# A change to a kernel

A Trainium2 kernel in raw Bass. Each change is traced through the code before it is run; then its result is given, and at the end why.

## The inputs

From the reference program:

~~~python
D_MODEL = 1024
BATCH = 1
SEQ = 2048
DEPTH = 1
D_MIX = D_MODEL
POOL_WINDOWS = (2, 4, 8, 16)
N_POOL_GROUPS = len(POOL_WINDOWS)
POOL_WIDTH = D_MIX // 4
POOL_GROUP = POOL_WIDTH // N_POOL_GROUPS
DIFF_WIDTH = D_MIX // 2
DIFF_HEAD_DIM = 64
DIFF_HEADS = DIFF_WIDTH // (2 * DIFF_HEAD_DIM)
SB_WIDTH = D_MIX - POOL_WIDTH - DIFF_WIDTH
SB_HEAD_DIM = 64
SB_HEADS = SB_WIDTH // SB_HEAD_DIM
D_IN = POOL_WIDTH + 3 * DIFF_WIDTH + 3 * SB_WIDTH
D_FF = -(-(8 * D_MODEL) // (3 * 256)) * 256
Q_BLOCK = 128
EPS = 1e-6
_first_inputs = first_inputs
_narrow_inputs = first_inputs
CHUNK = 128
MIX_WIDTH = D_MODEL
GMLP_WIDTH = MIX_WIDTH // 2
GMLP_GROUP_DIM = 128
N_GMLP_GROUPS = GMLP_WIDTH // GMLP_GROUP_DIM
RET_WIDTH = MIX_WIDTH - GMLP_WIDTH
RET_HEAD_DIM = 128
N_RET_HEADS = RET_WIDTH // RET_HEAD_DIM
ROPE_THETA = 10000.0
PROJ_SIZES = [GMLP_WIDTH, GMLP_WIDTH, GMLP_WIDTH, RET_WIDTH, RET_WIDTH, RET_WIDTH, RET_WIDTH]
PROJ_WIDTH = sum(PROJ_SIZES)
def setup_inputs(seed=0):
    out = dict(first_inputs(seed))
    for name, value in second_inputs(seed + 1).items():
        if name != "x":
            out[name + "_2"] = value
    return out
def setup_inputs(seed=0):
    import zlib
    import numpy as np
    out = dict(_drawn_inputs(seed))
    spreads = {}
    factors = {'lam_q1': 8.0, 'g_pre_2': 2.8, 'ret_gn_g_2': 2.67}
    for name, (base, spread) in spreads.items():
        noise = np.random.default_rng([zlib.crc32(name.encode()), seed]).standard_normal(out[name].shape)
        drawn = base * np.exp(spread * noise) if base else spread * noise
        out[name] = __import__('jax').numpy.asarray(drawn.astype(out[name].dtype))
    for name, factor in factors.items():
        out[name] = (out[name] * factor).astype(out[name].dtype)
    return out
~~~

## The kernel

This version passes the check below. Parts that the changes do not touch are left out, as marked.

~~~python
import itertools
import math
from collections import deque
from contextlib import ExitStack
import numpy as np
import concourse.bass as bass
from concourse import mybir
F32 = mybir.dt.float32
FR = mybir.dt.float32r
I32 = mybir.dt.int32
BF = mybir.dt.bfloat16
ACT = mybir.ActivationFunctionType
ALU = mybir.AluOpType
AX = mybir.AxisListType.X
S = 2048
# ... lines 16 to 22 left out
NG = 11
# ... lines 24 to 65 left out
    def inc(self, name, event, by=1):
        if name not in self.sems:
            self.sems[name] = self.ctx.enter_context(self.nc.semaphore(name))
        self.count[name] = self.count.get(name, 0) + by
        self.at[event] = (name, self.count[name])
        return self.sems[name], by
# ... lines 72 to 80 left out
        self.engine, self.sig, self.seen = engine, sig, {}
    def wait_ge(self, *event):
        if isinstance(self.engine, Counting):
            return
        name, value = self.sig.at[event]
        if self.seen.get(name, 0) < value:
            self.engine.wait_ge(self.sig.sems[name], value)
            self.seen[name] = value
class Ring:
    def __init__(self, n, held=()):
        self.held = [()] * n
# ... lines 92 to 94 left out
    def take(self, *freed):
        i = self.n % len(self.held)
        self.n += 1
        before, self.held[i] = self.held[i], freed
        return i, before
# ... lines 100 to 133 left out
def order_of_work():
    steps = []
    do = steps.append
# ... lines 137 to 142 left out
    def rstd(stream, key, n, c0, width, after, src="ss"):
        do(("rstd", key, n, c0, width, tuple(after), src, tuple(used_rstd[stream])))
        del used_rstd[stream][:]
    used_rstd = {"proj": [], "att": []}
    def projections():
        bank = Ring(4)
        staged = Ring(4)
        mm = {"n": 0}
        late = []
        puts = []
        def put_later(step):
            if puts:
                do(puts.pop(0))
            if step:
                puts.append(step)
        def after(us, *steps):
            chores.append((spent["proj"] + us, steps))
# ... lines 160 to 162 left out
        def flush(held=0):
            while late:
                late.pop(0)(held)
# ... lines 166 to 177 left out
            w = wt["used"]
            while wt["split"] < 2 * w + 2:
                split_half()
            wt["used"] += 1
            if ahead:
                split_half()
            return w
        def turn_round(rd, g, made, kind, free, evr=None, held=0, kps=range(4)):
# ... lines 186 to 192 stand in the diff
                do(("turn_x", rd, g, (2 * kp, 2 * kp + 1), b, before, made, kind, free, evs))
        def norm_scale(nm, c, g, engines, after=()):
            rstd("proj", (nm, c, g), 2, 2 * g, 1024, [("sq", nm, c, t) for t in (2 * g, 2 * g + 1)])
            for t in (2 * g, 2 * g + 1):
                do(("scale", nm, c, t, engines[t], (("rstd", nm, c, g),) + tuple(after)))
                used_rstd["proj"].append(("xs", nm, c, t))
        def scaled(nm, c, g):
            return tuple(("xs", nm, c, t) for t in (2 * g, 2 * g + 1))
        def f_block(w, rd, first, done):
            banks = []
            for f in range(2):
                u = unit()
                b, before = bank.take(done("frees", f, u, None))
                banks.append((u, b))
# ... lines 207 to 225 left out
        def t_block(ws, rd, dones, ahead=None, parts=(range(8),)):
            for g in range(2):
                if g:
                    flush()
                for w, done in zip(ws, dones):
                    u = unit()
                    b, before = bank.take(done("frees", g, u, None))
# ... lines 233 to 283 left out
        big_free = {0: (), 1: ()}
# ... lines 285 to 290 left out
        for c in range(NC):
# ... lines 292 to 346 left out
            big_free = {0: (("mm", us[0]),), 1: (("mm", us[1]),)}
# ... lines 348 to 354 left out
        rows_free = (("gps",),)
# ... lines 356 to 358 left out
        for c in range(NC):
            rd = ("y", c)
            if c == 0:
                turn_round(rd, 0, (("y", c, 0),), "y", big_free[0])
            late.append(lambda held, rd=rd, free=big_free[1]: turn_round(rd, 1, (("y", c, 1),), "y", free, None, held))
            rd2 = ("n2", c)
            def added(i):
                def done(what, g, u, b):
# ... lines 367 to 369 left out
                    if i == 3:
                        for t in (2 * g, 2 * g + 1):
                            do(("square", "n2", c, t, "xh", "xs", t, (("res", u), ("xp", rd, g, 7))))
                        norm_scale("n2", c, g, MIXED)
                        big_free[g] = (("mm", u),)
                return done
            yield from t_block([next_weights(False), next_weights(False)], rd, [added(0), added(1)])
            yield from t_block([next_weights(False), next_weights(False)], rd, [added(2), added(3)],
                               lambda kps: turn_round(rd2, 0, scaled("n2", c, 0), "n2", big_free[0], kps=kps))
            late.append(lambda held, free=big_free[1]: turn_round(rd2, 1, scaled("n2", c, 1), "n2", free, None, held))
            junk_last = gb_free
            at_free = [gb_free, gb_free]
            gates = {s: (("xp", rd2, 1, 7),) for s in range(4)}
            made = {}
            def fed(t, u):
                nonlocal junk_last
                free = tuple(e for h in gates.values() for e in h)
                do(("weigh_row", c, t, (("res", u),) + free))
                do(("square", "fin", c, t, "xh", "junk", t, (("res", u),) + junk_last))
                do(("square", "pre", c, t, "xs", "junk", 4 + t, (("yw", c, t), ("sq", "fin", c, t))))
                junk_last = (("sq", "pre", c, t),)
                if t % 2:
                    gg = t // 2
                    do(("rstd_pair", c, gg, tuple(used_rstd["proj"])))
                    used_rstd["proj"] = []
# ... lines 395 to 402 stand in the diff
                        ends = i == len(gs) - 1
                        for t in (2 * h, 2 * h + 1):
                            for n in range(2):
                                if i == 0:
                                    u = unit()
                                    banks.append((u,) + bank.take(("res", u)))
                                u, b, before = banks[2 * (t % 2) + n]
                                do(("gemm_d", u, w, t, n, b, before if i == 0 else (), made[g], g % 2, i == 0, ends))
                                if ends:
                                    do(("add_out", c, u, b, t, 512 * n, 512))
                                if ends and g == NG - 1 and 2 * t + n > 4:
                                    turn_first((2 * t + n - 5,))
                                yield 1.4
                            if ends and g == NG - 1 and h == 0:
                                fed(t, u)
                            if ends and t > 1 or len(gs) == 1 and t == 1:
                                split_half()
                        if h:
                            wslot[w % 2] = (("mm" if ends else "part", u),)
                            at_free[g % 2] = wslot[w % 2]
                            if not ends:
                                split_half()
                            elif g == NG - 1:
                                turn_first((3,))
                                for t in (2, 3):
                                    fed(t, banks[2 * (t % 2) + 1][0])
            def turn_first(kps):
                turn_round(("pre", c), 0, scaled("pre", c, 0), "pre", big_free[0], evr, kps=kps)
            evr = Ring(8)
            downs = []
            for kind, g in ffn_order():
                if kind == "g":
                    w = next_weights()
                    held = []
                    def done(what, f, u, b):
                        if what == "frees":
                            return ("sg", u)
                        held.append((u, b))
                        if f:
                            s = 2 * (g % 2)
                            do(("gate", c, held, s, gates[s] + gates[s + 1]))
                    yield from f_block(w, rd2, g == 0, done)
                elif kind == "u":
                    w = next_weights()
                    made[g] = ()
                    def done(what, f, u, b):
# ... lines 449 to 451 left out
                        do(("up", c, u, b, s, f, held[f][0], g % 2, at_free[g % 2]))
                        gates[s] = (("ah", u), ("al", u))
                        made[g] += (("ah", u), ("al", u))
                    yield from f_block(w, rd2, False, done)
                    if g == NG - 1:
                        big_free = {0: (("mm", mm["n"] - 1),), 1: (("mm", mm["n"] - 1),)}
                        do(("load_row", "final_norm_g", c, rows_free))
                else:
                    downs.append(g)
                    if g % 2 == 0:
# ... lines 462 to 476 stand in the diff
            turns, keys = Ring(1, all4.held[2:3]), Ring(1, all4.held[3:4])
            small_first = None
            yb_after = None
            ystores = []
            grow = Ring(2)
            pending = deque()
            tmp_after = ret_after = ()
# ... lines 484 to 487 left out
            def take_row(which, g, read):
                row, before = grow.take(read)
                do(("load_grow", which, c, g, row, before))
                return row
            def store(made, c0):
# ... lines 493 to 495 left out
                ystores.append(("yu", c, c0))
                stored.append(made)
            def gmlp_norm(p, gi, buf, tok):
                g = 2 * p + gi
                row = take_row("gmlp", g, ("gv", c, g))
                def norm():
                    do(("gmlp_stats", c, g, buf, tok))
                    rstd("proj", ("gm", c, g), 4, 4, 1.0, [("ag", "gmlp", c, g)], "mv")
                    do(("gmlp_norm", c, g, buf, row))
                    used_rstd["proj"].append(("gv", c, g))
                return norm
            def gmlp_mix(p, gi, buf):
                def mix():
                    b, before = turns.take(("gmx", c, 2 * p + gi))
                    do(("gmlp_mix", c, 2 * p + gi, buf, before))
                return mix
            def gmlp_out(p, gi, buf, gbuf, tok):
                def out():
                    do(("gmlp_out", c, 2 * p + gi, gi, buf, gbuf, tok, yb_after))
                    store(("gy", c, 2 * p + gi), 256 * p + 128 * gi)
                    pb_held[buf] = pb_held[gbuf] = (("gy", c, 2 * p + gi),)
# ... lines 517 to 534 left out
            def ret_steps(h, bufs, toks):
# ... lines 536 to 543 left out
                row = take_row("ret", h, ("rn", c, h))
# ... lines 545 to 556 left out
            def turn_y2(g, i, b, before):
                ks = ((0, 1), (4, 5), (6, 7), (2, 3))[i]
# ... lines 559 to 641 left out
            bank = Ring(4, bank.held + turns.held + keys.held)
# ... lines 643 to 668 left out
            rows_free = (("fy", c, 3),)
            pace[0] = 1.0
            gb_free = tuple(("out", c, t) for t in range(4)) + (("sq", "out", c, 3),)
    def attention():
# ... lines 673 to 703 left out
        def finish_head(c, j):
# ... lines 705 to 708 left out
            def scale():
# ... lines 710 to 715 left out
        def in_halves(n, fn, first=False):
# ... lines 717 to 826 left out
    proj, att = projections(), attention()
    spent = {"proj": 0.0, "att": 0.0, "paced": 0.0}
    pace = [1.0]
# ... lines 830 to 857 left out
        if start is None and kv_first and 0 in proj_done:
# ... lines 859 to 864 left out
def build(nc, I, const, out, scr):
    with ExitStack() as ctx:
# ... lines 867 to 869 left out
        XH = sbt("XH", 4096)
        XS = sbt("XS", 4096)
# ... lines 872 to 876 left out
        ROW = sbt("ROW", 1024)
# ... lines 878 to 890 left out
        PS = [ctx.enter_context(nc.psum_tensor(f"PS{i}", [128, 512], F32)) for i in range(8)]
        def smc(a, n):
            return SM[:, a:a + n]
        G1C, G2C, GPC = smc(0, 8), smc(8, 8), smc(16, 8)
        SHC, SCC = smc(24, 8), smc(32, 8)
# ... lines 896 to 898 left out
        SS, RV, RT = smc(64, 16), smc(80, 16), smc(96, 16)
        RSTD = smc(112, 16)
# ... lines 901 to 917 left out
        xh = XH[:, :].rearrange("p (t d) -> p t d", t=4)
        xs = XS[:, :].rearrange("p (t d) -> p t d", t=4)
# ... lines 920 to 939 left out
        QS, KS, VS, US, YS, GP, GWS = scr["QS"], scr["KS"], scr["VS"], scr["US"], scr["YS"], scr["GP"], scr["GWS"]
# ... lines 941 to 943 left out
        def ev(i):
            return GB[:, 2048 + 256 * i:2048 + 256 * i + 256]
# ... lines 946 to 997 left out
        inc, landed = sig.inc, sig.landed
        def tensor_program(pe):
# ... lines 1000 to 1004 left out
            def gemm_f(u, w, f, part, ks, b, before, rd):
# ... lines 1006 to 1010 left out
                for k in ks:
                    on.wait_ge("w_lo", 2 * w + k // 4)
                    for g in ((0, 1) if part is None else (part,)):
                        on.wait_ge("xh", rd, g, k)
                        on.wait_ge("xl", rd, g, k)
# ... lines 1016 to 1018 left out
            def gemm_t(u, w, g, v, ks, b, before, rd):
# ... lines 1020 to 1023 left out
                for k in ks:
                    on.wait_ge("w_lo", 2 * w + k // 4)
                    on.wait_ge("xh", rd, g, k)
                    on.wait_ge("xl", rd, g, k)
# ... lines 1028 to 1041 left out
            def turn_x(rd, g, ks, b, before, made, kind, free, evs):
# ... lines 1043 to 1045 left out
                for i, k in enumerate(ks):
                    for t in range(2):
                        if kind == "y2":
                            src = y2_tile(2 * g + t)[:, 128 * k:128 * k + 128]
                        elif kind == "y2g":
                            src = pbv(evs[k - 2])[:, 2 * g + t, 0:128]
                        else:
                            src = xs[:, 2 * g + t, 128 * k:128 * k + 128]
                        m = pe.transpose(PS[b][:, 256 * i + 128 * t:256 * i + 128 * t + 128], src, ident)
                m.then_inc(*inc("x_turned", ("xp", rd, g, ks[-1])))
# ... lines 1056 to 1074 left out
            def turn_p(x, r, w, p, made, bbefore):
# ... lines 1076 to 1078 left out
                src = probs(p)
# ... lines 1080 to 1082 left out
            def pv(c, x, r, j, qt, kb, w, s, vs, en, first, last, o_before):
# ... lines 1084 to 1089 left out
                hi, lo = turned(s)
# ... lines 1091 to 1115 left out
            def make_gw(g, b, before):
# ... lines 1117 to 1121 left out
            def gmlp_mix(c, g, B, before):
# ... lines 1123 to 1168 left out
        def scalar_program(act):
# ... lines 1170 to 1176 left out
            def split_w(n, slot_free):
                hi, _ = wf(n // 2)
# ... lines 1179 to 1182 left out
                act.activation(hi[:, 1024 * i:1024 * i + 1024], rawp(n), ACT.Copy).then_inc(*inc("w_hi", ("w_hi", n)))
            def square(nm, c, t, src, to, col, after):
                for e in after:
                    on.wait_ge(*e)
                dst = junk if to == "junk" else xs[:, t, :]
                if nm == "out" and t:
                    on.wait_ge("sq", nm, c, t - 1)
                act.activation(dst, {"xh": xh, "xs": xs, "o": og}[src][:, t, :], ACT.Square,
                               accum_out=SS[:, col:col + 1]).then_inc(*inc("squared", ("sq", nm, c, t)))
            def rstd_pair(c, g, used):
                v, r = pair(RV, g), pair(RSTD, g)
                on.wait_ge("var", "pre", c, g)
                for e in used:
                    on.wait_ge(*e)
                act.activation(r, v, ACT.Ln).then_inc(*inc("norm_log", ("lnv", "pre", c, g)))
                on.wait_ge("lnv", "pre", c, g)
                act.activation(r, r, ACT.Exp, scale=-0.5).then_inc(*inc("norm_log", ("y0", "pre", c, g)))
            def rstd(key, n, c0, width, after, src, used):
                v, r = RV[:, c0:c0 + n], RSTD[:, c0:c0 + n]
                on.wait_ge("var", *key)
                for e in used:
                    on.wait_ge(*e)
                act.activation(r, v, ACT.Ln).then_inc(*inc("norm_log", ("lnv",) + key))
                on.wait_ge("lnv", *key)
                act.activation(r, r, ACT.Exp, scale=-0.5).then_inc(*inc("norm_log", ("y0",) + key))
            def scale(nm, c, t, engine, after):
# ... lines 1209 to 1211 left out
                    on.wait_ge(*e)
                on.wait_ge("sq", nm, c, t)
                src, r = (xs, pre_col(t)) if nm == "pre" else (xh, RSTD[:, t:t + 1])
                act.activation(xs[:, t, :], src[:, t, :], ACT.Identity, scale=r).then_inc(*inc("scaled_a", ("xs", nm, c, t)))
            def turn_x(rd, g, ks, b, before, made, kind, free, evs):
                for e in free:
                    on.wait_ge(*e)
                for i, k in enumerate(ks):
# ... lines 1220 to 1227 stand in the diff
                            m = act.activation(hi, src, ACT.Copy)
                        else:
                            on.wait_ge("first")
                            if rd[0] != "n1":
                                on.wait_ge("const")
                            if kind == "y":
                                on.wait_ge("dgc")
                            m = act.activation(hi, src, ACT.Identity, scale=scale_col(kind, k))
                    m.then_inc(*inc("x_hi", ("xh", rd, g, k)))
            def store_qk(c, u, kind, b, s, sbefore, ft):
# ... lines 1238 to 1240 left out
                act.activation(stage(s)[0], PS[b][:, :], ACT.Identity,
                               scale=0.125 if kind == "q" else 1.0).then_inc(*inc("qkv_hi", ("qh", u)))
            def store_v(c, u, b, s, sbefore, ft, g):
# ... lines 1244 to 1246 left out
                act.activation(stage(s)[0], PS[b][:, :], ACT.Copy).then_inc(*inc("qkv_hi", ("qh", u)))
# ... lines 1248 to 1250 left out
            def put_qk(c, u, kind, s, ft):
                on.wait_ge("qh", u)
                on.wait_ge("ql", u)
                for a, src in enumerate(stage(s)):
                    for r in range(2):
                        rows = src[64 * r:64 * r + 64, :].bitcast(F32)
# ... lines 1257 to 1261 left out
            def put_v(c, u, s, ft, g):
                on.wait_ge("qh", u)
                on.wait_ge("ql", u)
                for a, src in enumerate(stage(s)):
                    for f in range(2):
                        view = src.rearrange("p (u n) -> p u n", u=2)[:, :, 128 * f:128 * f + 128]
                        act.dma_start(VS[ft + f, c, :, 2 * g:2 * g + 2, a, :], view.bitcast(F32)).then_inc(*landed(f"s_st{s}", ("qst", u)))
            def soft_exp(x, r, m, kb, w, b, s, before, m_after):
# ... lines 1270 to 1273 left out
                act.activation(probs(s)[:, 0:w], PS[4 + b][:, 0:w], ACT.Exp, bias=nm, accum_out=sm).then_inc(*inc("p_exp", ("ex", x, r)))
            def soft_factors(c, g, m, nk, x):
                nm, sm, f = [a.rearrange("p (r c) -> p r c", r=2)[:, :, 0:nk] for a in norm_cols(m, 0, 8)]
                on.wait_ge("gm", c, g)
                for r in range(2):
                    act.activation(f[:, r, :], nm[:, r, :], ACT.Exp, scale=-1.0,
                                   bias=SC2[:, 4 * m + r:4 * m + r + 1]).then_inc(*inc("p_factor", ("gf", c, g, r)))
            def split_p(x, r, w, s, sbefore):
# ... lines 1282 to 1284 left out
                act.activation(turned(s)[0][:, 0:w], PS[6][:, 0:w], ACT.Copy).then_inc(*inc("p_hi", ("th", x, r)))
            def sb_logs(x, r, w, b, a_, before):
# ... lines 1287 to 1292 left out
                act.activation(a, a, ACT.Exp, scale=-1.0).then_inc(*inc("sb_log", ("sex", x, r)))
                on.wait_ge("sex", x, r)
                act.activation(a, a, ACT.Ln, bias=1.0).then_inc(*inc("sb_log", ("sln", x, r)))
# ... lines 1296 to 1319 left out
            def up(c, u, b, s, f, gu, a, at_free):
# ... lines 1321 to 1323 left out
                act.activation(at[a][:, 0, f, :], gated(s), ACT.Copy).then_inc(*inc("act_hi", ("ah", u)))
# ... lines 1325 to 1329 left out
            def rotary_tables(c):
# ... lines 1331 to 1333 left out
                act.activation(cosf, cosf, ACT.Sin, scale=0.5).then_inc(*inc("sines", ("sn", c, 1)))
                act.preload_act_table_set(EXP_LN)
            def take_p(u, b, buf, g, after):
# ... lines 1337 to 1339 left out
                act.activation(pbv(buf)[:, 2 * g:2 * g + 2, :], two(b), ACT.Copy).then_inc(*inc("p_taken", ("pc", u)))
# ... lines 1341 to 1346 left out
            def ret_gate(c, h, B, made):
                gs = pbv(B)[:, :, 128:256]
                for e in made:
                    on.wait_ge(*e)
                act.activation(gs, gs, ACT.Silu).then_inc(*inc("mix_gate", ("rg", c, h)))
                act.preload_act_table_set(EXP_LN)
            def ret_turn(c, h, B, before, read):
# ... lines 1354 to 1356 left out
                act.activation(qT, PS[2][:, :], ACT.Copy).then_inc(*inc("ret_qk", ("rq", c, h)))
                act.activation(kT, PS[3][:, :], ACT.Copy).then_inc(*inc("ret_qk", ("rk", c, h)))
            def take_o(c, u, b, g, n0, after):
# ... lines 1360 to 1362 left out
                act.activation(og[:, 2 * g:2 * g + 2, n0:n0 + 256], two(b), ACT.Copy).then_inc(*inc("o_taken", ("oc", u)))
# ... lines 1364 to 1370 left out
        def vector_program(dve):
# ... lines 1372 to 1390 left out
            def rstd(key, n, c0, width, after, src, used):
# ... lines 1392 to 1394 left out
                s = MV.rearrange("p (c a) -> p c a", a=2)[:, :, 1] if src == "mv" else SS[:, c0:c0 + n]
                dve.tensor_scalar(v, s, 1.0 / width, EPS, ALU.mult, ALU.add).then_inc(*inc("norm_step", ("var",) + key))
                on.wait_ge("y0", *key)
                dve.tensor_tensor(t, r, r, ALU.mult).then_inc(*inc("norm_step", ("y1",) + key))
                on.wait_ge("y1", *key)
                dve.tensor_tensor(t, t, v, ALU.mult).then_inc(*inc("norm_step", ("y2",) + key))
                on.wait_ge("y2", *key)
                dve.tensor_scalar(t, t, -0.5, 1.5, ALU.mult, ALU.add).then_inc(*inc("norm_step", ("y3",) + key))
                on.wait_ge("y3", *key)
                dve.tensor_tensor(r, r, t, ALU.mult).then_inc(*inc("norm_step", ("rstd",) + key))
            def scale(nm, c, t, engine, after):
# ... lines 1406 to 1410 left out
                src, r = (xs, pre_col(t)) if nm == "pre" else (xh, RSTD[:, t:t + 1])
                dve.tensor_scalar(xs[:, t, :], src[:, t, :], r, None, ALU.mult).then_inc(*inc("scaled_v", ("xs", nm, c, t)))
            def weigh_row(c, t, after):
                for e in after:
                    on.wait_ge(*e)
                on.wait_ge("row", "final_norm_g", c)
                dve.tensor_tensor(xs[:, t, :], xh[:, t, :], ROW[:, :], ALU.mult).then_inc(*inc("row_weighed", ("yw", c, t)))
            def rstd_pair(c, g, used):
                key = ("pre", c, g)
                v, r, t_ = pair(RV, g), pair(RSTD, g), pair(RT, g)
                s1, s2 = SS[:, 2 * g:2 * g + 2], SS[:, 4 + 2 * g:6 + 2 * g]
                v1, v2 = RV[:, 2 * g:2 * g + 2], RV[:, 4 + 2 * g:6 + 2 * g]
                tv = RT[:, 4 + 2 * g:6 + 2 * g]
                on.wait_ge("sq", "pre", c, 2 * g + 1)
                dve.tensor_scalar(v1, s1, 1.0 / 1024, EPS, ALU.mult, ALU.add).then_inc(*inc("norm_step", ("v1",) + key))
                dve.tensor_scalar(tv, s2, 1.0 / 1024, None, ALU.mult).then_inc(*inc("norm_step", ("v2",) + key))
                on.wait_ge("v2", *key)
                dve.scalar_tensor_tensor(v2, v1, EPS, tv, ALU.mult, ALU.add).then_inc(*inc("norm_step", ("var",) + key))
                on.wait_ge("y0", *key)
                dve.tensor_tensor(t_, r, r, ALU.mult).then_inc(*inc("norm_step", ("y1",) + key))
                on.wait_ge("y1", *key)
                dve.tensor_tensor(t_, t_, v, ALU.mult).then_inc(*inc("norm_step", ("y2",) + key))
                on.wait_ge("y2", *key)
# ... lines 1434 to 1439 stand in the diff
                if kind == "pre":
                    on.wait_ge("xp", rd, g, ks[-1])
                    on.wait_ge("mod")
                    for i, k in enumerate(ks):
                        for e in evs[i][1]:
                            on.wait_ge(*e)
                        dve.tensor_scalar(ev(evs[i][0]), PS[b][:, 256 * i:256 * i + 256], GPC[:, k:k + 1], SHC[:, k:k + 1], ALU.mult,
                                          ALU.add).then_inc(*inc("x_out", ("xe", rd, g, k)))
                    on.wait_ge("xh", rd, g, ks[1])
                    on.wait_ge("xe", rd, g, ks[1])
                    dve.tensor_tensor(los[1], ev(evs[1][0]), his[1], ALU.subtract).then_inc(*inc("x_lo", ("xl", rd, g, ks[1])))
                    return
                on.wait_ge("xh", rd, g, ks[-1])
                for i, k in enumerate(ks):
                    src = PS[b][:, 256 * i:256 * i + 256]
                    if kind in ("y2", "y2g"):
                        m = dve.tensor_tensor(los[i], src, his[i], ALU.subtract)
                    else:
                        m = dve.scalar_tensor_tensor(los[i], src, scale_col(kind, k), his[i], ALU.mult, ALU.subtract)
                    m.then_inc(*inc("x_lo", ("xl", rd, g, k)))
# ... lines 1460 to 1464 left out
            def store_qk(c, u, kind, b, s, sbefore, ft):
                hi, lo = stage(s)
                on.wait_ge("qh", u)
                dve.scalar_tensor_tensor(lo, PS[b][:, :], 0.125 if kind == "q" else 1.0, hi.bitcast(F32), ALU.mult,
                                         ALU.subtract).then_inc(*inc("qkv_lo", ("ql", u)))
            def store_v(c, u, b, s, sbefore, ft, g):
                hi, lo = stage(s)
                on.wait_ge("qh", u)
                dve.tensor_tensor(lo, PS[b][:, :], hi.bitcast(F32), ALU.subtract).then_inc(*inc("qkv_lo", ("ql", u)))
            def pool_load(c, u_stored, free):
                for e in free:
                    on.wait_ge(*e)
                dve.memset(pw, 0.0).then_inc(*inc("pool_step", ("pwz", c)))
            def pool_sums(c, f):
# ... lines 1479 to 1482 left out
                    src, n, w = ua, 0, 1
                    on.wait_ge("ul", c, 1)
                    while w < hi_w:
# ... lines 1486 to 1492 left out
                        src = dst
# ... lines 1494 to 1544 left out
            def split_p(x, r, w, s, sbefore):
                hi, lo = [a[:, 0:w] for a in turned(s)]
                on.wait_ge("th", x, r)
                dve.tensor_tensor(lo, PS[6][:, 0:w], hi.bitcast(F32), ALU.subtract).then_inc(*inc("p_lo", ("tl", x, r)))
            def take_out(c, x, r, j, qt, en, O_before):
                parts = 128 // en
                dst = outs_of(j)[:, 128 * qt:128 * qt + 128].rearrange("p (r e) -> p r e", r=parts)
                src = PS[7][:, 0:256].rearrange("p (r a e) -> p r a e", r=parts, a=2)
# ... lines 1553 to 1555 left out
                dve.tensor_copy(dst, src[:, :, 0, :]).then_inc(*inc("o_step", ("o1", c, j, qt)))
                on.wait_ge("o1", c, j, qt)
                dve.tensor_tensor(dst, src[:, :, 1, :], dst, ALU.add).then_inc(*inc("o_step", ("o2", c, j, qt)))
# ... lines 1559 to 1585 left out
            def add_out(c, u, b, t, n0, n=256):
# ... lines 1587 to 1592 left out
                else:
                    dst = xh[:, t, n0:n0 + n]
# ... lines 1595 to 1600 left out
            def make_gw(g, b, before):
# ... lines 1602 to 1610 left out
                    dve.tensor_scalar(acc, a, CC[:, 0:1], None, ALU.mult).then_inc(*inc("ada_step", ("ada", g, n)))
                else:
                    on.wait_ge("ada", g - 1, n)
                    dve.scalar_tensor_tensor(acc, a, CC[:, g:g + 1], acc, ALU.mult, ALU.add).then_inc(*inc("ada_step", ("ada", g, n)))
            def ada_cols(b, before):
                on.wait_ge("modm")
                dve.tensor_copy(MODC, PS[b][:, 0:16]).then_inc(*inc("ada_step", ("modc",)))
                on.wait_ge("modc")
                dve.tensor_tensor(SHC, SHC, MODC[:, 0:8], ALU.add).then_inc(*inc("ada_step", ("shc",)))
                dve.tensor_tensor(SCC, SCC, MODC[:, 8:16], ALU.add).then_inc(*inc("ada_step", ("scc0",)))
                on.wait_ge("scc0")
                dve.tensor_scalar_add(SCC, SCC, 1.0).then_inc(*inc("ada_step", ("scc1",)))
                on.wait_ge("scc1")
                dve.tensor_tensor(GPC, GPC, SCC, ALU.mult).then_inc(*inc("ada_step", ("mod",)))
            def ada_rows(bb):
                dve.memset(ONEM, 1.0).then_inc(*inc("ada_step", ("onem",)))
                for n, (b, _) in enumerate(bb):
                    ns = slice(512 * n, 512 * n + 512)
                    on.wait_ge("gpm", n)
                    on.wait_ge("rbl")
                    dve.tensor_tensor(ROW[:, ns], PS[b][:, :], ADA[0][:, ns], ALU.add).then_inc(*inc("ada_step", ("gpa", n)))
                    on.wait_ge("gpa", n)
# ... lines 1633 to 1644 stand in the diff
                    on.wait_ge(*e)
                dve.tensor_copy(POSF, posi).then_inc(*inc("rot_step", ("an", c, "p")))
                on.wait_ge("an", c, "p")
                for t in range(4):
                    dve.tensor_scalar(cos[:, t, :], invf, POSF[:, t:t + 1], None, ALU.mult).then_inc(*inc("rot_step", ("an", c, t)))
                on.wait_ge("an", c, 3)
                magic = 12582912.0
                dve.tensor_scalar(sinf, cosf, 1.0 / (2 * math.pi), magic, ALU.mult, ALU.add).then_inc(*inc("rot_step", ("an", c, 8)))
# ... lines 1653 to 1673 left out
            def gmlp_stats(c, g, B, made):
                stats4("gmlp", c, g, lambda i: pbv(B)[:, i, 128:256], made)
            def ret_stats(c, h, bufs):
                stats4("ret", c, h, lambda i: pbv(bufs[0])[:, i, 0:128], (("rc", c, h),))
            def gmlp_norm(c, g, B, row):
                on.wait_ge("rstd", "gm", c, g)
                on.wait_ge("grow", "gmlp", c, g)
                for i in range(4):
                    v = pbv(B)[:, i, 128:256]
                    dve.tensor_scalar(v, v, MV[:, 2 * i:2 * i + 1], RSTD[:, 4 + i:5 + i], ALU.subtract,
# ... lines 1684 to 1686 left out
                dve.tensor_tensor(v, v, grow(row), ALU.mult).then_inc(*inc("mix_step", ("gv", c, g)))
            def gmlp_mix(c, g, B, before):
# ... lines 1689 to 1752 left out
            def ret_norm(c, h, bufs, row, yb_after):
                A, B = pbv(bufs[0]), pbv(bufs[1])
                on.wait_ge("rstd", "rt", c, h)
                on.wait_ge("grow", "ret", c, h)
                for i in range(4):
                    v = A[:, i, 0:128]
                    dve.tensor_scalar(v, v, MV[:, 2 * i:2 * i + 1], RSTD[:, 4 + i:5 + i], ALU.subtract,
                                      ALU.mult).then_inc(*inc("mix_step", ("rn0", c, h)))
                on.wait_ge("rn0", c, h)
                dve.tensor_tensor(A[:, :, 0:128], A[:, :, 0:128], grow(row), ALU.mult).then_inc(*inc("mix_step", ("rn", c, h)))
# ... lines 1763 to 1767 left out
            def finish(c, t, g):
                on.wait_ge("rstd", "out", c, g)
                on.wait_ge("row", "gp", c)
                on.wait_ge("sq", "out", c, t)
                dve.scalar_tensor_tensor(og[:, t, :], og[:, t, :], RSTD[:, t:t + 1], ROW[:, :], ALU.mult,
                                         ALU.mult).then_inc(*inc("out_normed", ("fy", c, t)))
                on.wait_ge("fy", c, t)
                dve.tensor_tensor(og[:, t, :], og[:, t, :], xh[:, t, :], ALU.add).then_inc(*inc("out_added", ("fz", c, t)))
            mine = dict(start=start, constants=constants, rstd=rstd, scale=scale, turn_x=turn_x, store_u=store_u, store_qk=store_qk,
# ... lines 1777 to 1783 stand in the diff
                    mine[kind](*a)
        def gpsimd_program(pool):
            on = Waits(pool, sig)
            def split_w(n, slot_free):
                hi, lo = [a[:, 1024 * (n % 2):1024 * (n % 2) + 1024] for a in wf(n // 2)]
                on.wait_ge("w_hi", n)
                pool.tensor_tensor(lo, rawp(n), hi.bitcast(F32), ALU.subtract).then_inc(*inc("w_lo", ("w_lo", n)))
            def turn_x(rd, g, ks, b, before, made, kind, free, evs):
                if kind != "pre":
                    return
# ... lines 1794 to 1799 stand in the diff
                on.wait_ge("g5", c, g)
                p1 = probs(p[0])[:, 0:w]
                pool.tensor_scalar(p1, p1, MX[:, q:q + 1], 1.0, ALU.mult, ALU.mult).then_inc(*inc("p_weighted", ("pw", x)))
            def head_scale(c, j):
                n = 4 if j < 4 else 8
                v = outs_of(j).rearrange("p (n e) -> p n e", n=n)
                on.wait_ge("rstd", "hd", c, j)
                pool.tensor_tensor(v, v, RSTD[:, 8:8 + n].rearrange("p (n a) -> p n a", a=1).broadcast_to([128, n, 512 // n]),
                                   ALU.mult).then_inc(*inc("head_normed", ("fm", c, j)))
            def up(c, u, b, s, f, gu, a, at_free):
                hi, lo = at[a][:, 0, f, :], at[a][:, 1, f, :]
                on.wait_ge("ah", u)
                pool.tensor_tensor(lo, gated(s), hi.bitcast(F32), ALU.subtract).then_inc(*inc("act_lo", ("al", u)))
# ... lines 1813 to 1821 left out
        def sync_program(sp):
# ... lines 1823 to 1830 left out
            def load_constants():
# ... lines 1832 to 1835 left out
                for d, s in ((G2C, col(I["norm2_g"][0, :])), (GPC, col(I["g_pre_2"][0, :])),
                             (SHC, col(I["b_ada_2"][0, 0:1024])), (SCC, col(I["b_ada_2"][0, 1024:2048])), (CC, col(I["c_2"][0, :])),
# ... lines 1838 to 1849 left out
            def load_x(use, c, t, after):
                for e in after:
                    on.wait_ge(*e)
                sp.dma_start(xh[:, t, :], x_v[:, 4 * c + t, :]).then_inc(*landed(f"s_x{t}", ("x", use, c, t)))
# ... lines 1854 to 1905 left out
            def load_y(c, g, after):
# ... lines 1907 to 1909 left out
                sp.dma_start(xs[:, 2 * g:2 * g + 2, :], ys_v[:, rows, :]).then_inc(*landed(f"s_yl{g}", ("y", c, g)))
# ... lines 1911 to 1915 left out
            def ada_rows(bb):
# ... lines 1917 to 1921 left out
                sp.dma_start(GP[0:1, :], ROW[0:1, :]).then_inc(*landed("s_gp", ("gps",)))
            def load_row(which, c, after):
                for e in after:
                    on.wait_ge(*e)
                src = GP[0:1, :] if which == "gp" else I[which].rearrange("(a d) -> a d", a=1)
                sp.dma_start(ROW[:, :], src.broadcast_to([128, 1024])).then_inc(*landed("s_row", ("row", which, c)))
# ... lines 1928 to 1940 left out
            def make_gw(g, b, before):
                on.wait_ge("gwm", g)
                sp.dma_start(GWS[:, g, :], gwmade).then_inc(*landed("s_gws", ("gws", g)))
            def load_grow(tag, c, g, row, before):
                for e in before:
                    on.wait_ge(*e)
                src = I["gmlp_ln_g_2" if tag == "gmlp" else "ret_gn_g_2"][0:1, 128 * g:128 * g + 128]
                sp.dma_start(GROW[:, 128 * row:128 * row + 128], src.broadcast_to([128, 128])).then_inc(*landed(f"s_gr{row}", ("grow", tag, c, g)))
# ... lines 1949 to 2013 left out
~~~

## The check

Each version is built for the chip and then run in the instruction-level simulator with its race detector on. The run must end, and the outputs must be finite and agree with the reference within bounds. A version can fail by a data race, a semaphore race, a deadlock, NaN or inf, wrong values, a read of memory that it has not written, or a refusal by the build. The simulator fills memory that was never written with NaN and refuses most reads of bytes that still belong to an earlier tile.

## Change 1, to the kernel above

~~~diff
--- before.py
+++ after.py
@@ -186,7 +186,8 @@
             for kp in kps:
                 if kp == 2:
                     bank.skip(held)
-                b, before = bank.take(("xh", rd, g, 2 * kp + 1), ("xl", rd, g, 2 * kp), ("xl", rd, g, 2 * kp + 1))
+                b, before = bank.take(("xh", rd, g, 2 * kp + 1), *((("xe", rd, g, 2 * kp + 1),) if evr else
+                                                                   (("xl", rd, g, 2 * kp), ("xl", rd, g, 2 * kp + 1))))
                 evs = None
                 if evr:
                     evs = [evr.take(("xh", rd, g, k), ("xl", rd, g, k)) for k in (2 * kp, 2 * kp + 1)]
@@ -395,8 +396,11 @@
                     for s in (t - 1, t):
                         do(("scale", "pre", c, s, MIXED[s], (("rstd", "pre", c, gg),)))
                         used_rstd["proj"].append(("xs", "pre", c, s))
+                    do(("ratio", c, gg))
             def d_blocks(gs):
                 ws = [next_weights(len(gs) == 1) for _ in gs]
+                if gs[-1] == NG - 1:
+                    pace[0] = 0.01
                 for h in range(2):
                     banks = []
                     for i, (g, w) in enumerate(zip(gs, ws)):
@@ -462,15 +466,17 @@
                         yield from d_blocks(downs)
                         downs = []
             at_last = at_free[0]
-            pace[0] = 0.8
             rd = ("pre", c)
-            late.append(lambda held, rd=rd, free=big_free[1], evr=evr: turn_round(rd, 1, scaled("pre", c, 1), "pre", free, evr, held))
-            for t in range(4):
-                do(("final_norm", c, t))
-                used_rstd["proj"].append(("fn", c, t))
-            rows_free = (("fn", c, 3),)
+            def turn_rest(held, free=big_free[1]):
+                turn_round(("pre", c), 1, scaled("pre", c, 1), "pre", free, evr, held)
+                for t in range(4):
+                    do(("final_norm", c, t))
+                    used_rstd["proj"].append(("fn", c, t))
+                pace[0] = 0.8
+            late.append(turn_rest)
+            rows_free = (("yw", c, 3),)
             do(("load_tables", c, at_last + gb_free + junk_last))
-            pb_held = [(("xp", rd, 0, 7),)] * 2 + [(("xp", rd, 1, 7),)] * 2
+            pb_held = [(("xp", rd, t // 2, 7), ("fn", c, t)) for t in range(4)]
             pbn = 0
             all4 = bank
             bank = Ring(2, all4.held[0:2])
@@ -1220,8 +1226,9 @@
                     hi = bigh[:, k, 256 * g:256 * g + 256]
                     src = PS[b][:, 256 * i:256 * i + 256]
                     if kind == "pre":
-                        on.wait_ge("xe", rd, g, k)
-                        m = act.activation(hi, ev(evs[i][0]), ACT.Copy)
+                        on.wait_ge("xp", rd, g, ks[-1])
+                        on.wait_ge("mod")
+                        m = act.activation(hi, src, ACT.Identity, scale=GPC[:, k:k + 1], bias=SHC[:, k:k + 1])
                     else:
                         on.wait_ge("xp", rd, g, ks[-1])
                         if kind in ("y2", "y2g"):
@@ -1434,6 +1441,14 @@
                 dve.tensor_scalar(t_, t_, -0.5, 1.5, ALU.mult, ALU.add).then_inc(*inc("norm_step", ("y3",) + key))
                 on.wait_ge("y3", *key)
                 dve.tensor_tensor(r, r, t_, ALU.mult).then_inc(*inc("norm_step", ("rstd",) + key))
+            def ratio(c, g):
+                key = ("pre", c, g)
+                t1, r1 = RT[:, 2 * g:2 * g + 2], RSTD[:, 2 * g:2 * g + 2]
+                v2, r2 = RV[:, 4 + 2 * g:6 + 2 * g], RSTD[:, 4 + 2 * g:6 + 2 * g]
+                on.wait_ge("rstd", *key)
+                dve.tensor_tensor(t1, v2, r2, ALU.mult).then_inc(*inc("norm_step", ("rt1",) + key))
+                on.wait_ge("rt1", *key)
+                dve.tensor_tensor(t1, t1, r1, ALU.mult).then_inc(*inc("norm_step", ("ratio", c, g)))
             def turn_x(rd, g, ks, b, before, made, kind, free, evs):
                 los = [bigl[:, k, 256 * g:256 * g + 256] for k in ks]
                 his = [bigh[:, k, 256 * g:256 * g + 256].bitcast(F32) for k in ks]
@@ -1633,12 +1648,10 @@
                     on.wait_ge("rgl")
                     dve.tensor_tensor(ROW[:, ns], ROW[:, ns], ADA[1][:, ns], ALU.mult).then_inc(*inc("ada_step", ("gp", n)))
             def final_norm(c, t):
-                on.wait_ge("rstd", "pre", c, t // 2)
-                on.wait_ge("row", "final_norm_g", c)
+                on.wait_ge("ratio", c, t // 2)
+                on.wait_ge("xs", "pre", c, t)
                 on.wait_ge("sq", "fin", c, t)
-                on.wait_ge("yw", c, t)
-                dve.scalar_tensor_tensor(xh[:, t, :], xh[:, t, :], RSTD[:, t:t + 1], ROW[:, :], ALU.mult,
-                                         ALU.mult).then_inc(*inc("final_normed", ("fn", c, t)))
+                dve.tensor_scalar(xh[:, t, :], xs[:, t, :], RT[:, t:t + 1], None, ALU.mult).then_inc(*inc("final_normed", ("fn", c, t)))
             def angles(c, free):
                 on.wait_ge("r2l", c)
                 for e in free:
@@ -1777,7 +1790,7 @@
                         store_v=store_v, pool_load=pool_load, pool_sums=pool_sums, pool_mix=pool_mix, soft_max=soft_max, soft_factors=soft_factors,
                         soft_finish=soft_finish, combine=combine, split_p=split_p, take_out=take_out, sb_scan=sb_scan, add_out=add_out, up=up, ada=ada,
                         ada_cols=ada_cols, ada_rows=ada_rows, final_norm=final_norm, angles=angles, rotary_tables=rotary_tables,
-                        make_gw=make_gw, weigh_row=weigh_row, rstd_pair=rstd_pair, gmlp_stats=gmlp_stats, ret_stats=ret_stats, gmlp_norm=gmlp_norm, gmlp_mix=gmlp_mix,
+                        make_gw=make_gw, weigh_row=weigh_row, ratio=ratio, rstd_pair=rstd_pair, gmlp_stats=gmlp_stats, ret_stats=ret_stats, gmlp_norm=gmlp_norm, gmlp_mix=gmlp_mix,
                         gmlp_out=gmlp_out, gmlp_end=gmlp_end, rotate=rotate, ret_scores=ret_scores, ret_out=ret_out, ret_norm=ret_norm, finish=finish)
             for kind, *a in steps:
                 if kind in mine:
@@ -1794,6 +1807,7 @@
                 k = ks[0]
                 hi, lo = bigh[:, k, 256 * g:256 * g + 256], bigl[:, k, 256 * g:256 * g + 256]
                 on.wait_ge("xh", rd, g, k)
+                on.wait_ge("xe", rd, g, k)
                 pool.tensor_tensor(lo, ev(evs[0][0]), hi.bitcast(F32), ALU.subtract).then_inc(*inc("x_lo_p", ("xl", rd, g, k)))
             def weigh_p(x, c, g, m, kb, w, p):
                 q = 8 * m + kb
~~~

### Trace

1. The diff in order.
   - `turn_round`: with `evr`, a bank is released by ("xh", odd k) and ("xe", odd k). The "xl" events are dropped.
   - `fed`: adds a `ratio` step per token pair. `d_blocks`: sets `pace[0] = 0.01` for the last group.
   - After the FFN: `turn_rest` goes on `late`. It holds the four group-1 `turn_x` steps and then the four `final_norm` steps, which used to be emitted directly. `rows_free` becomes ("yw", c, 3). `pb_held` becomes ("xp", rd, t//2, 7) plus ("fn", c, t) for buffers 0 to 3.
   - Scalar `turn_x`, "pre": reads `PS[b]` with GPC and SHC instead of `ev`.
   - Vector: new `ratio` in RT[:, 2g:2g+2]. `final_norm` reads `xs` and RT and writes `xh`. `ratio` is registered in `mine`.
   - Pool `turn_x`: adds a wait on "xe".

2. Does `ratio` keep the arithmetic? With v1 = ms(x)+EPS and s2 the mean square of x·w, v2 = s2 + EPS·v1. The second norm gives x·w/sqrt(v2), so the scaled `xs` carries r2. The first norm needs x·w·r1, which is `xs`·r1/r2. Since v2·r2 = 1/r2, `t1 = v2*r2` followed by `t1*r1` is exactly that factor. `pre_col` is not printed, but the layout `pair(RSTD, g)` with columns 4+2g fits r2. The values close.

3. Are the RT columns kept until `final_norm`? g=0 writes columns 0-1 and g=1 writes 2-3. `rstd_pair` for g=1 writes columns 2, 3, 6 and 7, before its own `ratio`. The gmlp rstd runs with c0=4 and n=4, so it writes 4 to 7. The next rstd takes `used_rstd["proj"]`, which includes the "fn" events, and a later rstd on columns 0-3 stands behind it in Scalar's queue. Its Vector steps on RT come after "y0", which Scalar posts after those waits. Closed.

4. Does each operand of `ratio` have a wait? `on.wait_ge("rstd", *key)` covers r1 and r2. v2 was written at "var", earlier on the same `norm_step` counter. "rt1" is waited for before the second multiply reads t1. A later Scalar write of RSTD columns 4-7 follows the gmlp "var", a higher count on the same semaphore. Closed.

5. ROW: `final_norm` no longer reads it. Its last reader is `weigh_row`, which posts ("yw", c, t) for t = 3. The "gp" load waits for `rows_free`. Closed.

6. `xs` and `xh`: `final_norm` waits for ("xs", "pre", c, t), so the scaled row has landed. It also waits for the "fin" square, a reader of `xh`. `weigh_row` read `xh` before "yw", which precedes the scaled result. Closed.

7. `ev` slots: the Vector "pre" path writes `ev(evs[i][0])` and posts "xe". Pool reads it for the even k, now after waits on "xh" and "xe". Vector waits for both before the odd subtract. Slots are released by "xh" and "xl". The low parts read `ev` and not PSUM, so dropping "xl" from the bank release leaves no PSUM reader uncovered. Closed.

8. Scalar and Vector on the same bank: Scalar waits for "xp" and "mod", then reads `PS[b][:, 256*i:256*i+256]`. Vector waits for "xp", "mod" and the ev slots, then reads the same bytes. Nothing orders the two reads. In the other kinds Vector waits for "xh" first. The Trainium skill's PSUM page says that ScalarE and VectorE reads of one bank and quadrant at once collide on silicon, reads against reads included. So this is a genuine hazard on the chip. Whether the simulator's detector counts two reads of equal bytes is not settled by the code. It stays a possible fault, and it depends on timing.

9. Who now waits for "fn"? `pb_held` for buffer 0 is (("xp", rd, 0, 7), ("fn", c, 0)). Before the change it was only ("xp", rd, 0, 7), which is available as soon as group 0 has been turned. The old form let buffers 0 and 1 be filled while group 1 was still unturned.

10. Emission order. `turn_first` emits group 0 during `d_blocks`. Group 1 waits in `late`. `t_block` runs `for g in range(2): if g: flush()`. So in the first token-major block the g=0 units come first, then `flush()` with held=0, which runs `turn_rest`, and then the g=1 units. `take_p(u, b, buf, g, after)` fills `pbv(buf)[:, 2*g:2*g+2, :]`, so a block's g=0 half goes into rows 0-1 of buffer `buf` before the flush. The caller that chooses `buf` and passes `after` is left out. The buffer count starts at `pbn = 0`, and `pb_held` is the list of holds for those buffers.

11. Following that order by hand, with buffer 0 and g=0:
   - Scalar: `take_p` g=0 waits for ("fn", c, 0), then comes `turn_x` of group 1, ks (0, 1).
   - Vector: `turn_x` of group 1, ks (0, 1), posts "xe" for 0 and 1 if "xp" arrives. It then stops at `on.wait_ge("xh", rd, g, ks[1])`. `final_norm` for t=0 comes after all four turns.
   - "xh" of group 1 comes only from Scalar's `turn_x`, which is behind `take_p` in Scalar's queue.
   - `take_p` waits for "fn", which is behind `turn_x` in Vector's queue.
   
   That is a closed cycle: Scalar waits for Vector and Vector waits for Scalar.

12. Could a deferred `take_p` avoid it? The bank is now `Ring(2, all4.held[0:2])`. Group 1's four turns take banks from that ring, and `flush()` is called with held=0, so they reuse the banks of the g=0 units. The PE turn waits for their release, presumably the "pc" event, and the release itself waits for "fn". Deferring the step would only move the cycle to PE. Before the change the same chain ended at ("xp", rd, 0, 7), already posted, and "fn" had no place in it.

13. `pace[0] = 0.01` and `0.8` change only how the two streams interleave. They do not move `final_norm` ahead of the group-1 turns. `turn_rest` fixes that order inside one function.

14. Ranking. The Scalar–Vector cycle through ("fn", c, 0) holds on every schedule, provided the first block after the FFN is a token-major one taken into buffer 0, as `take_p`, `t_block` and the old split of `pb_held` indicate. The PSUM read pair of step 8 is timing-dependent and uncertain in the simulator. The arithmetic and the RT, ROW and `ev` handling close. The forecast is a deadlock, with doubt left by the unprinted caller.

Verdict before the run: it deadlocks (chance of passing: 36 in 100).

### Result

The version failed with a data race.

~~~text
PsumBankConflict: PSUM bank conflict (core 0): Activation READ(PS2) and the earlier DVE READ(PS2) both use PSUM bank 2, partitions 0-31, and nothing orders them: the earlier instruction is DVE instruction #1336 and engine Activation is only synchronized with DVE instructions through #1333.
Prior Instruction I-37188 : DVE TensorScalarPtr out=[dt.float32@GB_set+2304:[[4608, 128], [1, 256]]] in=[dt.float32@PS2_set+256:[[512, 128], [1, 256]], dt.float32@SM_set+17:[[592, 128], [1, 1]], dt.float32@SM_set+25:[[592, 128], [1, 1]]] op0=AluOpType.mult reverse0=False op1=AluOpType.add reverse1=False apply_transpose=False is_tensor_scalar_addr=False is_scalar_tensor_tensor=False is_tensor_tensor_scan=False negate_second_output=False  update:S[x_out]++1
Current Instruction I-29565 : ACT Activation wait:S[ada_step]>=29 out=[dt.float32r@BIG_set:[[8192, 128], [1, 256]]] in=[dt.float32@PS2_set:[[512, 128], [1, 256]], dt.float32@SM_set+24:[[592, 128], [1, 1]], dt.float32@SM_set+16:[[592, 128], [1, 1]], 0] func=ActivationFunctionType.Identity  update:S[x_hi]++1
~~~

## Trying a fix

Step 8 found this pair: DVE #1336 reads PS2+256 with SM columns 17 and 25, the odd slice, while Activation reads PS2 with columns 16 and 24, synchronized only through #1333. A repair can order Scalar's reads after both Vector reads; one "xe" wait on `ks[-1]` in Scalar's `turn_x` does that.

~~~diff
--- before.py
+++ after.py
@@ -1229,4 +1229,5 @@
                         on.wait_ge("xp", rd, g, ks[-1])
                         on.wait_ge("mod")
+                        on.wait_ge("xe", rd, g, ks[-1])
                         m = act.activation(hi, src, ACT.Identity, scale=GPC[:, k:k + 1], bias=SHC[:, k:k + 1])
                     else:
~~~

Both Vector reads of the bank now precede both Scalar reads, and the next use of the bank still waits for the odd "xh". Vector posts both "xe" events before it waits for this turn's "xh", so the new wait closes no cycle by itself. The larger risk is the cycle of step 11: group 1's turns stand before `final_norm`, while buffer 0 waits for "fn". The reported read concerns group 0, so the first fault may have hidden it. Chance of passing: 52 in 100.

The patched version deadlocked.

~~~text
DeadlockException: Deadlock detected!
simulate(): machine quiescent with 6 timeline(s) still parked — deadlock:
  Core 0: ACT waits for DVE, DVE waits for PE, PE waits for ACT.
  Core 0: ACT is stuck at I-29609 (Activation, kernel.py:1348): final_normed (Sem155) is 0 and must be >= 1. DVE I-37322 (TensorScalarPtr, kernel.py:1655) would add 1, but comes 20 instructions after I-37290, where DVE is stuck; 15 more instructions would add to it.
  Core 0: DVE is stuck at I-37290 (EventSemaphore, just before kernel.py:1462): x_turned (Sem100) is 52 and must be >= 53. PE I-7530 (Matmult, kernel.py:1060) would add 1, but comes 4 instructions after I-7526, where PE is stuck; 107 more instructions would add to it.
[cut]
~~~

### A second try, on top of the first

The run shows that the PSUM fault is gone and that the cycle it hid, traced in step 11, now shows. ACT waits at kernel.py:1348, likely `take_p`, for `final_normed` 1 while it is 0. DVE would post it at I-37322, 20 instructions after I-37290, where it waits for `x_turned` 53 at 52. PE would post that at I-7530 but is stuck at I-7526 and waits for ACT, likely over a bank that `take_p` must release. The message is cut after DVE's line. The line of the change at fault is `for t in range(4):` in `turn_rest`: buffer 0 waits for ("fn", c, 0), placed behind group 1's turns. Rows 0 and 1 of `xs` belong to group 0, so their `final_norm` steps can precede the flush. Rows 2 and 3 can stay deferred, since their buffers also wait for group 1.

~~~diff
--- before.py
+++ after.py
@@ -468,7 +468,10 @@
             at_last = at_free[0]
             rd = ("pre", c)
+            for t in (0, 1):
+                do(("final_norm", c, t))
+                used_rstd["proj"].append(("fn", c, t))
             def turn_rest(held, free=big_free[1]):
                 turn_round(("pre", c), 1, scaled("pre", c, 1), "pre", free, evr, held)
-                for t in range(4):
+                for t in (2, 3):
                     do(("final_norm", c, t))
                     used_rstd["proj"].append(("fn", c, t))
~~~

The first two `final_norm` steps need only the ratio, the scaled row and the "fin" square, all emitted earlier, so ACT can fill buffers 0 and 1, release the banks and reach group 1's turns. The old holds of buffers 2 and 3 on ("xp", rd, 1, 7) imply that they are taken only after the flush, where the other two steps precede them. The remaining risk is a left-out reader or a later fault that the simulator has not yet reached. Chance of passing: 84 in 100.

The patched version passed the check.

The run confirms both patches together; the patched version was not run on a chip. They cure the faults: Scalar's reads wait for both Vector reads, and fn 0 and 1 no longer stand behind group 1's turns. Given up is the deferral of those two `final_norm` steps; 2 and 3 keep it. That `take_p` is the waiting step can be counted: change 1 and the first patch add eight lines above its activation, line 1340 of the first version, which makes it the message's line 1348. That `take_p` releases PE's bank, and when buffers 2 and 3 are taken, rest on left-out lines.

## Why change 1 failed

The PSUM fault is decided by a rule of the Trainium skill's PSUM page: two engines on one bank and quadrant collide, reads against reads and disjoint columns included. Before the change Scalar's "pre" branch read `ev` and left PSUM alone. A chip would be harmed: when such reads overlap, the page reports `PSUM_COLLISION`, status 1004 and mostly wrong reader data.

The deadlock is decided by queue order: an engine that stops at a wait posts nothing that stands behind it. Before the change buffers 0 and 1 were held only by ("xp", rd, 0, 7), which does not depend on group 1's turns.

The trace in hindsight. Step 8 found the unordered reads and the page's rule, then set them aside: "Whether the simulator's detector counts two reads of equal bytes is not settled". The rule goes by bank and quadrant, so equal bytes are not needed.

Step 14 then called the pair timing-dependent and ranked the cycle above it. Whether the two reads overlap on a chip does depend on timing, but the message faults the missing order: "nothing orders them". `turn_first` emits the group-0 "pre" turns inside `d_blocks`, before the group-1 turns that the cycle of step 11 needs. The conflict was met first, so the verdict of a deadlock named the wrong first failure.

The cycle was real all the same. The first try's run ended in a deadlock of ACT, DVE and PE, so it closed through PE as well, by the bank release that step 12 presumed. Step 11's assumption "if "xp" arrives" did not hold: DVE stopped at that wait, before the one for "xh". The release of the bank remains an inference from the message and left-out lines.

To carry over. When an engine is given a new access to PSUM, check that a wait or a chain of waits orders it against every other engine's access to that bank and quadrant, reads and disjoint columns included. When a buffer gains a new event to wait for, check that the event is not queued behind work that needs the buffer's taker to go on.
